# A change to a kernel

A Trainium2 kernel in raw Bass for eight cores. Each change is traced through the code before it is run; then its result is given, and at the end why.

## The inputs

From the reference program:

~~~python
D_MODEL = 1024
BATCH = 8
SEQ = 2048
DEPTH = 1
DEC_BATCH = 128
DEC_SEQ = 4
PAST_LEN = 16384
PAGE_SIZE = 128
D_MIX = D_MODEL
D_POOL = D_MIX // 2
D_CONV = D_MIX - D_POOL
POOL_WINDOWS = (2, 4, 8, 16)
N_POOL_GROUPS = len(POOL_WINDOWS)
POOL_GC = D_POOL // N_POOL_GROUPS
POOL_BUF = max(POOL_WINDOWS) - 1
N_CONV_HEADS = 8
CONV_HEAD_DIM = D_CONV // N_CONV_HEADS
CONV_W = 3
D_FF = 2816
D_IN_PROJ = D_POOL + 3 * D_CONV
RMS_EPS = 1e-6
kernel_name = 'hybrid_pool_shortconv_convffn_step'
def setup_inputs(seed: int = 0) -> dict:
    key = jax.random.key(seed)
    ks = jax.random.split(key, 24)
    f32 = jnp.float32
    nrm = lambda k, s, sc: jax.random.normal(k, s, f32) * sc
    return {
        'x_prompt': nrm(ks[0], (BATCH, SEQ, D_MODEL), 1.0),
        'x_sample': nrm(ks[1], (DEC_BATCH, DEC_SEQ, D_MODEL), 1.0),
        'state_pool': nrm(ks[2], (DEPTH, DEC_BATCH, POOL_BUF, D_POOL), 1.0),
        'state_conv': nrm(ks[3], (DEPTH, DEC_BATCH, CONV_W - 1, D_CONV), 1.0),
        'state_ffn': nrm(ks[4], (DEPTH, DEC_BATCH, CONV_W - 1, 2 * D_FF), 1.0),
        'c_prompt': nrm(ks[5], (BATCH, D_MODEL), 1.0),
        'c_sample': nrm(ks[6], (DEC_BATCH, D_MODEL), 1.0),
        'w_ada': nrm(ks[7], (DEPTH, D_MODEL, 6 * D_MODEL), 0.02),
        'b_ada': nrm(ks[8], (DEPTH, 6 * D_MODEL), 0.02),
        'g_pre_mix': 1.0 + nrm(ks[9], (DEPTH, D_MODEL), 0.05),
        'g_post_mix': 1.0 + nrm(ks[10], (DEPTH, D_MODEL), 0.05),
        'g_pre_ffn': 1.0 + nrm(ks[11], (DEPTH, D_MODEL), 0.05),
        'g_post_ffn': 1.0 + nrm(ks[12], (DEPTH, D_MODEL), 0.05),
        'w_in': nrm(ks[13], (DEPTH, D_MODEL, D_IN_PROJ), D_MODEL ** -0.5),
        'pool_w': nrm(ks[14], (DEPTH, N_POOL_GROUPS, POOL_GC, POOL_GC), POOL_GC ** -0.5),
        'pool_scale': 1.0 + nrm(ks[15], (DEPTH, D_POOL), 0.1),
        'conv_w': nrm(ks[16], (DEPTH, CONV_W, D_CONV), CONV_W ** -0.5),
        'w_out': nrm(ks[17], (DEPTH, D_MIX, D_MODEL), D_MIX ** -0.5),
        'ffn_w_up': nrm(ks[18], (DEPTH, D_MODEL, 2 * D_FF), D_MODEL ** -0.5),
        'ffn_conv_w': nrm(ks[19], (DEPTH, CONV_W, 2 * D_FF), CONV_W ** -0.5),
        'ffn_w_down': nrm(ks[20], (DEPTH, D_FF, D_MODEL), D_FF ** -0.5),
    }
~~~

## The kernel

This version passes the check below. Parts that the changes do not touch are left out, as marked.

~~~python
import numpy as np
from contextlib import ExitStack
import concourse.bass as bass
import concourse.mybir as mybir
from concourse.bass_utils import run_bass_kernel_spmd
F32 = mybir.dt.float32
BF16 = mybir.dt.bfloat16
AF = mybir.ActivationFunctionType
ALU = mybir.AluOpType
NCORES = 8
D = 1024
KC = 8
T = 2048
NS = 16
DS = 4
TS = NS * DS
NTOK = T + TS
DFF = 2816
NPAIR = 22
NCH = 44
EPS = 1e-6
WIN = (2, 4, 8, 16)
PB = 15
NV = 196
V_GPRE = 0
V_GFFN = 8
V_BADA = 16
V_PSC = 48
V_CW = 52
V_FW = 64
LAT = 0.2
SLACK = 0.25
DMA_US_PER_BYTE = 1.0 / 332e3
DMA_LEAD = 3.5
class Region:
    __slots__ = ("name", "w", "r")
    def __init__(self, name=""):
        self.name = name
        self.w = None
        self.r = []
    def alias(self, olds):
        for o in olds:
            if o.w is not None:
                self.r.append(o.w)
            self.r.extend(o.r)
class Sem:
    __slots__ = ("h", "count")
    def __init__(self, h):
        self.h = h
        self.count = 0
class Op:
    __slots__ = ("eng", "fn", "deps", "order", "sig", "need", "dma", "sem", "n", "idx", "cost", "nbytes", "start", "fin")
def _free(ap):
    n = 1
    for s in ap.shape[1:]:
        n *= s
    return n
class Gauge:
    def __init__(self, eng):
        self.eng = eng
        self.us = 0.0
        self.nbytes = 0
    def matmul(self, out, lhsT, rhs, start=True, stop=True):
        n = _free(rhs)
        self.us += max(0.06, 0.00042 * n) if n > 64 else 0.05
    def transpose(self, out, in_, ident):
        self.us += 0.17 if in_.dtype == F32 else 0.085
    def activation(self, out=None, in_=None, func=None, bias=None, scale=None, accum_out=None):
        self.us += 0.2 + 0.0008 * _free(in_) + (0.2 if accum_out is not None else 0.0) + (0.1 if scale is not None else 0.0)
    def _vec(self, out, base, rate):
        n = _free(out)
        if self.eng == "pool":
            self.us += 0.1 + 0.0023 * n
        else:
            self.us += base + rate * n
    def tensor_tensor(self, out, a, b, op):
        self._vec(out, 0.15, 0.00105)
    def scalar_tensor_tensor(self, out, a, s, b, op0, op1):
        self._vec(out, 0.21, 0.00105)
    def tensor_scalar(self, out, a, s1, s2, op0, op1=None):
        self._vec(out, 0.17, 0.0006)
    def tensor_copy(self, out, a):
        self._vec(out, 0.1, 0.0006)
    def reciprocal(self, out, a):
        self._vec(out, 0.16, 0.001)
    def memset(self, out, v):
        self._vec(out, 0.06, 0.0004)
    def dma_start(self, out=None, in_=None):
        self.us += 0.9 if self.eng == "pool" else 0.06
        n = 4
        for s in in_.shape:
            n *= s
        self.nbytes += n
class Sched:
    ENGS = ("pe", "act", "dve", "pool", "sp")
    def __init__(self):
        self.ops = {e: [] for e in self.ENGS}
        self.all = []
        self.last_pool_dma = None
        self.last_sem = {}
    def _mk(self, eng, fn, reads, writes, deps):
        o = Op()
        o.eng = eng
# ... lines 104 to 128 left out
        o.deps = d
# ... lines 130 to 135 left out
        return o
    def op(self, eng, fn, reads=(), writes=(), deps=()):
        return self._mk(eng, fn, reads, writes, deps)
    def dma(self, eng, fn, sem, n, reads=(), writes=(), deps=()):
        o = self._mk(eng, fn, reads, writes, deps)
        o.dma = True
# ... lines 142 to 166 left out
        def admit(o):
            t = 0.0
            for x in o.deps:
                t = max(t, x.fin + LAT)
            for x in o.order:
                t = max(t, x.start + (x.cost if not x.dma else 0.0))
            ready[o] = t
            cand[o.eng].append(o)
# ... lines 175 to 210 left out
    def finalize(self, esems):
        self.arrange()
        for o in self.all:
            for d in o.deps:
                d.need = True
        for e in self.ENGS:
            cnt = 0
            for o in self.ops[e]:
                if o.need and not o.dma:
                    cnt += 1
                    o.sig = (esems[e], cnt)
# ... lines 222 to 242 left out
def chain(K, eng, fns, reads, writes):
    o = None
    for f in fns:
        o = K.op(eng, f, reads=reads, writes=writes)
    return o
def mm_group(out_ap, lhs_list, rhs_list):
    def fn(e):
        n = len(lhs_list)
        inst = None
        for i in range(n):
            inst = e.matmul(out_ap, lhs_list[i], rhs_list[i], start=(i == 0), stop=(i == n - 1))
        return inst
    return fn
def mm_part(out_ap, lhs_list, rhs_list, first, last):
    def fn(e):
        n = len(lhs_list)
        inst = None
        for i in range(n):
            inst = e.matmul(out_ap, lhs_list[i], rhs_list[i], start=(first and i == 0), stop=(last and i == n - 1))
        return inst
    return fn
def tr_group(outs, ins, ident):
    def fn(e):
        inst = None
        for o, i in zip(outs, ins):
            inst = e.transpose(o, i, ident)
        return inst
    return fn
def build_program():
    nc = bass.Bass("TRN2", target_bir_lowering=False)
    es = ExitStack()
    def din(name, shape):
        return nc.dram_tensor(name, list(shape), F32, kind="ExternalInput").ap()
    def dout(name, shape):
        return nc.dram_tensor(name, list(shape), F32, kind="ExternalOutput").ap()
# ... lines 278 to 293 left out
    y_d = dout("y", [NTOK, D])
# ... lines 295 to 299 left out
    ARENA_BYTES = 207 * 1024
    arena = es.enter_context(nc.sbuf_tensor("arena", [128, ARENA_BYTES // 2], BF16))
# ... lines 302 to 322 left out
    def overlap(lo, hi, olds):
        return [r for ap, regs in olds if place[id(ap)][0] < hi and lo < place[id(ap)][1] for r in regs]
    VECS = alloc([128, NV], F32)
    VD = alloc([128, 16], F32)
    CTS = alloc([128, KC, 18], F32)
    SC = alloc([128, KC, 18], BF16)
    REP = alloc([128, KC, 192], BF16)
# ... lines 330 to 333 left out
    IDB = alloc([128, 128], BF16)
    STAT = alloc([128, 8, 20], F32)
    INVC = alloc([128, 4, 16], F32)
    HALO = alloc([128, NCH, 2], F32)
    CORR = alloc([128, NCH, 2], F32)
    EPSB = alloc([128, 1], F32)
    NPC = alloc([128, 4, PB + 2], F32)
    RING_N = 4
    ring_off = cur[0]
    RING = [alloc([128, KC, 256], BF16) for _ in range(RING_N)]
# ... lines 344 to 348 left out
    NXT = 4
    XT = [alloc([128, D], F32) for _ in range(NXT)]
    TMP = alloc([128, D], F32)
    IDF = TMP[:, 0:128]
# ... lines 353 to 361 left out
    WINP = alloc([128, KC, 512], BF16)
    WINJ = [alloc([128, KC, 384], BF16) for _ in range(4)]
    x_off = cur[0]
    HB = [alloc([128, KC, 512], BF16) for _ in range(2)]
    HS = alloc([128, KC, TS], BF16)
    POOLW = alloc([128, 4, 128], BF16)
    VW = 528
    VB = [alloc([128, VW], F32) for _ in range(4)]
    TT_ = [alloc([128, VW], F32) for _ in range(2)]
    SBW = NS * (PB + DS)
    TP = [alloc([128, SBW], F32) for _ in range(2)]
    QB = [alloc([128, 514], F32) for _ in range(4)]
    XC = alloc([128, 512], F32)
    ACC = alloc([128, 512], F32)
    DB = [alloc([128, 512], BF16) for _ in range(2)]
    VS = alloc([128, 4, NS, PB + DS], F32)
    QS = alloc([128, 4, NS, 2 + DS], F32)
    XCS = alloc([128, TS], F32)
    ACCS = alloc([128, TS], F32)
    DBS = alloc([128, 4, TS], BF16)
# ... lines 382 to 384 left out
    WOUT = alloc([128, KC, D], BF16)
    BY = [alloc([128, KC, 512], BF16) for _ in range(2)] + [BY2]
    y_end = cur[0]
    cur[0] = x_end
    PADA = [alloc([128, KC, 256], BF16) for _ in range(8)]
    assert cur[0] <= y_end
    cur[0] = y_end
    BYS = alloc([128, KC, TS], BF16)
# ... lines 393 to 396 left out
    XNS = QB[0].bitcast(BF16)[:, 0:D]
# ... lines 398 to 400 left out
    GTP = alloc([128, D], F32)
    GTS = alloc([128, D], F32)
    USB = [alloc([128, 4, NS, 6], F32) for _ in range(2)]
    TSB = [alloc([128, 4, TS], F32) for _ in range(2)]
# ... lines 405 to 408 left out
    GT_ = alloc([128, NPAIR, G2COLS], BF16)
    assert cur[0] <= x_end
    cur[0] = x_end
    WDN = alloc([128, NPAIR, D], BF16)
    ROWB2 = WDN[:, 18:20, :].rearrange("p a n -> p (a n)").bitcast(F32)
    ROWG2 = WDN[:, 20:22, :].rearrange("p a n -> p (a n)").bitcast(F32)
    STF = alloc([128, NCH, 32], F32)
    STFP = alloc([128, NCH, 2], F32)
    print("SBUF bytes/partition: phase1 %d, phase2 %d of %d" % (p1_end, cur[0], ARENA_BYTES))
    PS = es.enter_context(nc.psum_tensor("ps", [128, 8, 512], F32))
    def psb(b):
        return PS[:, b, :].bitcast(BF16)
    def new_sem(name):
        return Sem(es.enter_context(nc.semaphore(name)))
    esems = {e: new_sem("e_" + e) for e in Sched.ENGS}
    K = Sched()
    R = Region
    r_ps = [R("ps%d" % i) for i in range(8)]
    r_ring = [R("ring%d" % i) for i in range(RING_N)]
    s_ring = [new_sem("ring%d" % i) for i in range(RING_N)]
    r_xt = [R("xt%d" % i) for i in range(NXT)]
# ... lines 430 to 432 left out
    r_tmp = R("tmp")
# ... lines 434 to 436 left out
    r_gt1, r_gt = R("gt1"), R("gt")
    r_npc = [R("npc%d" % i) for i in range(8)]
    out_ops = []
# ... lines 440 to 443 left out
    def next_xt():
        assert xt_free, "out of XT slots"
        return xt_free.pop(0)
    def release_xt(i):
        assert i not in xt_free
        xt_free.append(i)
    def next_misc():
        misc_i[0] += 1
        return new_sem("misc%d" % misc_i[0])
    def finish():
# ... lines 454 to 457 left out
            def _(e):
                K.emit("pe", e)
            @block.scalar
            def _(e):
                K.emit("act", e)
            @block.vector
            def _(e):
                K.emit("dve", e)
            @block.gpsimd
            def _(e):
                K.emit("pool", e)
            @block.sync
            def _(e):
                K.emit("sp", e)
        es.close()
        return nc
    def dma1(eng, out_ap, in_ap, reads=(), writes=(), sem=None, deps=()):
        return K.dma(eng, lambda e: [e.dma_start(out=out_ap, in_=in_ap)], sem if sem is not None else next_misc(), 1,
                     reads=reads, writes=writes, deps=deps)
    def flat(ap):
        return ap.rearrange("p k n -> p (k n)")
    def ring_load(src):
        i = ring_i[0] % RING_N
        ring_i[0] += 1
        dma1("pool", flat(RING[i]), src, writes=[r_ring[i]], sem=s_ring[i])
        return i
    def tile_rows(t):
        return (t * 128, 128) if t < 16 else (T, TS)
    ST_SS1, ST_RS1, ST_SSM, ST_RSM, ST_SS2, ST_RS2, ST_SSF, ST_RSF = range(8)
    r_stat = [[R("stat%d_%d" % (k, t)) for t in range(17)] for k in range(8)]
    def rms_act(src_ap, rows, k_ss, k_rs, t, src_regs, junk, r_junk):
        K.op("act", lambda e: e.activation(out=junk, in_=src_ap, func=AF.Square, accum_out=STAT[0:rows, k_ss, t:t + 1]),
             reads=src_regs, writes=[r_stat[k_ss][t], r_junk])
        K.op("act", lambda e: e.activation(out=STAT[0:rows, k_rs, t:t + 1], in_=STAT[0:rows, k_ss, t:t + 1],
                                           func=AF.Sqrt, bias=EPSB[0:rows, :], scale=1.0 / D),
             reads=[r_stat[k_ss][t], r_eps], writes=[r_stat[k_rs][t]])
    def rms_recip(rows, k_rs, t):
        K.op("dve", lambda e: e.reciprocal(STAT[0:rows, k_rs, t:t + 1], STAT[0:rows, k_rs, t:t + 1]),
             reads=[r_stat[k_rs][t]], writes=[r_stat[k_rs][t]])
    def load_x(t, src_d, reads=(), deps=(), eng="sp"):
        r0, rows = tile_rows(t)
        xi = next_xt()
        dma1(eng, XT[xi][0:rows, :], src_d[r0:r0 + rows, :], reads=reads, writes=[r_xt[xi]], sem=s_xt[xi] if eng == "sp" else None, deps=deps)
        return xi
# ... lines 502 to 510 left out
    xload = {}
    def h_load(t, eng="sp"):
        xload[t] = load_x(t, x_d, eng=eng)
    def h_buf(t):
        return (XN2[0], r_xn2[0]) if t == 16 else (XN1[t % 4], r_xn1[t % 4])
    def h_act(t):
        r0, rows = tile_rows(t)
        xi = xload[t]
        xn, r_xn = h_buf(t)
        rms_act(XT[xi][0:rows, :], rows, ST_SS1, ST_RS1, t, [r_xt[xi]], xn[0:rows, :], r_xn)
    def h_dve(t):
        r0, rows = tile_rows(t)
        xi = xload.pop(t)
        xn, r_xn = h_buf(t)
        rms_recip(rows, ST_RS1, t)
        K.op("dve", lambda e: e.tensor_scalar(xn[0:rows, :], XT[xi][0:rows, :], STAT[0:rows, ST_RS1, t:t + 1], None, ALU.mult),
             reads=[r_xt[xi], r_stat[ST_RS1][t]], writes=[r_xn])
        release_xt(xi)
# ... lines 529 to 532 left out
    def ada_src(vec, p):
        k = vec * 4 + p
        if vec < 2:
            return wada1_d[k * 128:(k + 1) * 128, :]
        return wada2_d[(k - 8) * 256:(k - 7) * 256, :].rearrange("(a q) n -> q a n", q=128)
    def ada_load(vec, p, deps=()):
        i = ada_i[0] % 2
        ada_i[0] += 1
        dma1("pool", RING[i].rearrange("p (a k) n -> p a (k n)", k=4), ada_src(vec, p), writes=[r_ring[i]], sem=s_ring[i], deps=deps)
        ada[(vec, p)] = (RING[i], r_ring[i])
# ... lines 543 to 548 left out
    def winj_load(j):
        dma1("pool", flat(WINJ[j]), winj_d[j * 128:(j + 1) * 128, :], writes=[r_win[1 + j]])
    winj_load(0)
    K.op("dve", lambda e: e.memset(EPSB, EPS), writes=[r_eps])
    def _invc(e):
        inst = None
        for g, w in enumerate(WIN):
            for t in range(w - 1):
                inst = e.memset(INVC[:, g, t:t + 1], 1.0 / (t + 1))
            inst = e.memset(INVC[:, g, w - 1:16], 1.0 / w)
        return inst
# ... lines 560 to 562 left out
    def _vd(e):
        e.tensor_scalar(VD[:, 0:8], VECS[:, V_BADA + 8:V_BADA + 16], 1.0, None, ALU.add)
        return e.tensor_scalar(VD[:, 8:16], VECS[:, V_BADA + 24:V_BADA + 32], 1.0, None, ALU.add)
    K.op("dve", _vd, reads=[r_vecs], writes=[r_vd])
    def _rep(e):
        e.tensor_copy(REP[:, :, 0:128], SC[:, :, 0:1].to_broadcast([128, KC, 128]))
        return e.tensor_copy(REP[:, :, 128:192].rearrange("p k (s r) -> p k s r", r=DS),
                             SC[:, :, 1:17].unsqueeze(3).to_broadcast([128, KC, NS, DS]))
# ... lines 571 to 585 left out
    def _z(e):
        inst = None
        for g in range(4):
            inst = e.memset(VB[g][:, 0:16], 0.0)
        for j in range(4):
            inst = e.memset(QB[j][:, 0:2], 0.0)
        for i in range(2):
            inst = e.memset(TP[i], 0.0)
        return inst
# ... lines 595 to 610 left out
    def h_tr(gi, bank, xns, r_xns_):
        outs, ins = [], []
        for kk in range(2):
            for tt in range(4):
                outs.append(psb(bank)[:, kk * 512 + tt * 128:kk * 512 + (tt + 1) * 128])
                ins.append(xns[tt][:, (2 * gi + kk) * 128:(2 * gi + kk + 1) * 128])
        K.op("pe", tr_group(outs, ins, IDB), reads=r_xns_ + [r_idb], writes=[r_ps[bank]])
    def h_ev(gi, bank, eng, GT, ST, r_mod, dst, c0, r_dst):
        def f(e):
            inst = None
            for kk in range(2):
                kc = 2 * gi + kk
                o_, i_ = dst[:, kc, c0:c0 + 512], psb(bank)[:, kk * 512:(kk + 1) * 512]
                if eng == "act":
                    inst = e.activation(out=o_, in_=i_, func=AF.Identity, bias=ST[:, kc, 0:1], scale=GT[:, kc, 0:1])
                else:
                    inst = e.tensor_scalar(o_, i_, GT[:, kc, 0:1], ST[:, kc, 0:1], ALU.mult, ALU.add)
            return inst
        K.op(eng, f, reads=[r_ps[bank]] + r_mod, writes=[r_dst])
    def samp_tr_ev(bank, xn, r_xn, GT, ST, r_mod, dst, c0, r_dst):
        K.op("pe", tr_group([psb(bank)[:, kc * 128:kc * 128 + TS] for kc in range(KC)],
                            [xn[0:TS, kc * 128:(kc + 1) * 128] for kc in range(KC)], IDB[0:TS, 0:TS]),
             reads=[r_xn, r_idb], writes=[r_ps[bank]])
        src = psb(bank).rearrange("p (k n) -> p k n", k=KC)[:, :, 0:TS].rearrange("p k (s r) -> p k s r", r=DS)
        o_ = dst[:, :, c0:c0 + TS].rearrange("p k (s r) -> p k s r", r=DS)
        chain(K, "dve", [lambda e: e.tensor_tensor(o_, src, GT[:, :, 1:17].unsqueeze(3).to_broadcast([128, KC, NS, DS]), ALU.mult),
                         lambda e: e.tensor_tensor(o_, o_, ST[:, :, 1:17].unsqueeze(3).to_broadcast([128, KC, NS, DS]), ALU.add)],
              [r_ps[bank]] + r_mod, [r_dst])
    def h_T(c, gi, bank, eng):
        h_tr(gi, bank, XN1, r_xn1)
        h_ev(gi, bank, eng, G1T, S1T, [r_g1, r_s1], HB[c % 2], 0, r_hb[c % 2][gi])
    def ada_piece(vec, p, bank, dst, r_dst, bcol, gcol):
        wt, r_wt = ada.pop((vec, p))
        def f(e):
            inst = None
            for q in range(2):
                for kc in range(KC):
                    inst = e.matmul(PS[:, bank, q * 18:(q + 1) * 18], wt[:, kc, q * 128:(q + 1) * 128], SC[:, kc, :],
                                    start=(kc == 0), stop=(kc == KC - 1))
            return inst
        op = K.op("pe", f, reads=[r_wt, r_sc], writes=[r_ps[bank]])
        src = PS[:, bank, 0:36].rearrange("p (q s) -> p q s", q=2)[:, :, 0:17]
        d = dst[:, 2 * p:2 * p + 2, :]
        b = (VD if gcol is not None else VECS)[:, bcol + 2 * p:bcol + 2 * p + 2].unsqueeze(2).to_broadcast([128, 2, 17])
        fns = [lambda e: e.tensor_tensor(d, src, b, ALU.add)]
        if gcol is not None:
            g_ = VECS[:, gcol + 2 * p:gcol + 2 * p + 2].unsqueeze(2).to_broadcast([128, 2, 17])
            fns.append(lambda e: e.tensor_tensor(d, d, g_, ALU.mult))
        chain(K, "dve", fns, [r_ps[bank], r_vd, r_vecs], [r_dst])
        return op
    def gate_piece(vec, p, bank, rowb, rowg, r_rows, dstP, dstS, r_dst):
        wt, r_wt = ada.pop((vec, p))
        sl = slice(p * 256, (p + 1) * 256)
        def f(e):
            inst = None
            for (M, m0, n0) in ((128, 0, 0), (TS, 128, 256)):
                for kc in range(KC):
                    inst = e.matmul(PS[0:M, bank, n0:n0 + 256], REP[:, kc, m0:m0 + M], wt[:, kc, :],
                                    start=(kc == 0), stop=(kc == KC - 1))
            return inst
        K.op("pe", f, reads=[r_wt, r_rep], writes=[r_ps[bank]])
        for (M, n0, dst) in ((128, 0, dstP), (TS, 256, dstS)):
            chain(K, "dve", [lambda e, M=M, n0=n0, dst=dst: e.tensor_tensor(dst[0:M, sl], PS[0:M, bank, n0:n0 + 256], rowb[0:M, sl], ALU.add),
                             lambda e, M=M, dst=dst: e.tensor_tensor(dst[0:M, sl], dst[0:M, sl], rowg[0:M, sl], ALU.mult)],
                  [r_ps[bank], r_rows], [r_dst])
    start_banks = [6, 7, 0, 1]
    for gi in range(4):
# ... lines 678 to 682 left out
    for gi in range(4):
        h_ev(gi, start_banks[gi], ("act", "dve")[gi % 2], G1T, S1T, [r_g1, r_s1], HB[0], 0, r_hb[0][gi])
    samp_tr_ev(2, XN2[0], r_xn2[0], G1T, S1T, [r_g1, r_s1], HS, 0, r_hs)
    misc_b = [0]
    misc_set = [[6, 7, 1]]
    def misc_bank():
        misc_b[0] += 1
        return misc_set[0][misc_b[0] % len(misc_set[0])]
    def mm_seq(jobs):
        def f(e):
            inst = None
            for (o_, l_, r_, st, sp_) in jobs:
                inst = e.matmul(o_, l_, r_, start=st, stop=sp_)
            return inst
        return f
    for rr in r_wout + [r for c in range(2) for r in r_by[c]]:
        rr.alias(r_pada)
    def wout_load():
        for hb in range(2):
            dma1("pool", WOUT[:, 4 * hb:4 * hb + 4, :], wout_d[4 * hb * 128:(4 * hb + 4) * 128, :].rearrange("(k q) n -> q k n", q=128),
                 writes=[r_wout[hb]])
        K.dma("pool", lambda e: [e.dma_start(out=ROWB1, in_=rows_d[0:1, :].to_broadcast([128, D])),
                                 e.dma_start(out=ROWG1, in_=rows_d[1:2, :].to_broadcast([128, D]))], next_misc(), 2,
              writes=[r_rows1])
    def proj(c, bank, wt, col0, sbank, scol):
        jobs = []
        for kc in range(KC):
            w = wt[:, kc, col0:col0 + 128]
            jobs.append((PS[:, bank, :], w, HB[c % 2][:, kc, :], kc == 0, kc == KC - 1))
            if sbank is not None:
                jobs.append((PS[:, sbank, scol:scol + TS], w, HS[:, kc, :], kc == 0, kc == KC - 1))
        return jobs
    p_n = [0]
    def P_item(c, g, samp):
        w = WIN[g]
        p_n[0] += 1
        BP = 0 if p_n[0] <= 6 and p_n[0] % 2 == 0 else 5
        sbank = misc_bank() if samp else None
        op = K.op("pe", mm_seq(proj(c, BP, WINP, g * 128, sbank, 0)), reads=[r_win[0]] + r_hb[c % 2] + ([r_hs] if samp else []),
                  writes=[r_ps[BP]] + ([r_ps[sbank]] if samp else []))
        V, rV = VB[g], r_vb[g]
        K.op("act", lambda e: e.activation(out=V[:, 16:528], in_=PS[:, BP, :], func=AF.Copy), reads=[r_ps[BP]], writes=[rV])
        bounds = []
        cur_lo = 16
        scur = 0
        for lev in range(g + 1, 0, -1):
            sh = 1 << (lev - 1)
            bounds.append((sh, max(cur_lo, sh)))
            cur_lo = max(cur_lo - sh, 0)
        bounds.reverse()
        srcb, rsrc = V, rV
        for n_, (sh, lo_) in enumerate(bounds):
            dstb, rdst = TT_[n_ % 2], r_tt[n_ % 2]
            K.op("dve", lambda e, dstb=dstb, srcb=srcb, lo_=lo_, sh=sh: e.tensor_tensor(
                dstb[:, lo_:528], srcb[:, lo_:528], srcb[:, lo_ - sh:528 - sh], ALU.add), reads=[rsrc], writes=[rdst])
            srcb, rsrc = dstb, rdst
        Sw, rSw = srcb, rsrc
        Dt, rD = DB[g % 2], r_db[g % 2]
        fns = [lambda e: e.scalar_tensor_tensor(Dt, Sw[:, 16:528], 1.0 / w, V[:, 16:528], ALU.mult, ALU.subtract)]
        if c == 0:
            fns.append(lambda e: e.tensor_tensor(Sw[:, 16:32], Sw[:, 16:32], INVC[:, g, :], ALU.mult))
            fns.append(lambda e: e.tensor_tensor(Dt[:, 0:16], Sw[:, 16:32], V[:, 16:32], ALU.subtract))
        chain(K, "dve", fns, [rSw, rV, r_invc], [rD, rSw])
        if c < 3:
            K.op("act", lambda e: e.activation(out=V[:, 1:16], in_=V[:, 513:528], func=AF.Copy), reads=[], writes=[rV])
        else:
            K.op("pool", lambda e: e.tensor_copy(NPC[:, g, 0:PB], V[:, 513:528]), reads=[rV], writes=[r_npc[g]])
        if samp:
            v3 = VS[:, g, :, :]
            vf = VS[:, g, :, :].rearrange("p s r -> p (s r)")
            ps3 = PS[:, sbank, 0:TS]
            K.op("act", lambda e: e.activation(out=v3[:, :, PB:PB + DS], in_=ps3.rearrange("p (s r) -> p s r", r=DS),
                                               func=AF.Copy), reads=[r_ps[sbank]], writes=[r_vs[g]])
            srcb, rsrc = vf, r_vs[g]
            for n_ in range(g + 1):
# ... lines 758 to 760 left out
                K.op("dve", lambda e, dstb=dstb, srcb=srcb, lo_=lo_, sh=sh: e.tensor_tensor(
                    dstb[:, lo_:SBW], srcb[:, lo_:SBW], srcb[:, lo_ - sh:SBW - sh], ALU.add), reads=[rsrc], writes=[rdst])
                srcb, rsrc = dstb, rdst
            s3 = srcb.rearrange("p (s r) -> p s r", r=PB + DS)
            K.op("dve", lambda e: e.scalar_tensor_tensor(DBS[:, g, :].rearrange("p (s r) -> p s r", r=DS), s3[:, :, PB:PB + DS],
                                                         1.0 / w, v3[:, :, PB:PB + DS], ALU.mult, ALU.subtract),
                 reads=[rsrc, r_vs[g]], writes=[r_dbs[g]])
        return op
    def PW_item(c, g):
        Dt, rD = DB[g % 2], r_db[g % 2]
        bk = misc_bank()
        op = K.op("pe", mm_group(PS[:, bk, :], [POOLW[:, g, :]], [Dt]), reads=[r_poolw, rD], writes=[r_ps[bk]])
        psc = VECS[:, V_PSC + g:V_PSC + g + 1]
        K.op("act", lambda e: e.activation(out=BY[c % 3][:, g, :], in_=PS[:, bk, :], func=AF.Copy, scale=psc),
             reads=[r_ps[bk], r_vecs], writes=[r_by[c][g]])
        return op
    def PWS_item():
        bs = misc_bank()
        def f(e):
            inst = None
            for g in range(4):
                inst = e.matmul(PS[:, bs, g * TS:(g + 1) * TS], POOLW[:, g, :], DBS[:, g, :], start=True, stop=True)
            return inst
        K.op("pe", f, reads=[r_poolw] + r_dbs, writes=[r_ps[bs]])
        def f_ev(e):
            inst = None
            for g in range(4):
                inst = e.activation(out=BYS[:, g, :], in_=PS[:, bs, g * TS:(g + 1) * TS], func=AF.Copy,
                                    scale=VECS[:, V_PSC + g:V_PSC + g + 1])
            return inst
        K.op("act", f_ev, reads=[r_ps[bs], r_vecs], writes=r_bys[0:4])
    def V_item(c, j, samp):
        bx, bc, bb = 2, 3, 4
        sbank = misc_bank() if samp else None
        for n_, bk in enumerate((bx, bc, bb)):
            K.op("pe", mm_seq(proj(c, bk, WINJ[j], 128 * n_, sbank, 64 * n_)),
                 reads=[r_win[1 + j]] + r_hb[c % 2] + ([r_hs] if samp else []),
                 writes=[r_ps[bk]] + ([r_ps[sbank]] if samp else []))
        w0 = VECS[:, V_CW + 0 * 4 + j:V_CW + 0 * 4 + j + 1]
        w1 = VECS[:, V_CW + 1 * 4 + j:V_CW + 1 * 4 + j + 1]
        w2 = VECS[:, V_CW + 2 * 4 + j:V_CW + 2 * 4 + j + 1]
        Q, rQ = QB[j], r_qb[j]
        K.op("act", lambda e: e.activation(out=XC, in_=PS[:, bx, :], func=AF.Copy), reads=[r_ps[bx]], writes=[r_xc])
        K.op("dve", lambda e: e.tensor_tensor(Q[:, 2:514], PS[:, bc, :], XC, ALU.mult), reads=[r_ps[bc], r_xc], writes=[rQ])
        K.op("act", lambda e: e.activation(out=ACC, in_=Q[:, 2:514], func=AF.Copy, scale=w2), reads=[rQ, r_vecs], writes=[r_acc])
        K.op("dve", lambda e: e.scalar_tensor_tensor(ACC, Q[:, 1:513], w1, ACC, ALU.mult, ALU.add), reads=[rQ, r_vecs], writes=[r_acc])
        K.op("dve", lambda e: e.scalar_tensor_tensor(ACC, Q[:, 0:512], w0, ACC, ALU.mult, ALU.add), reads=[rQ, r_vecs], writes=[r_acc])
        K.op("dve", lambda e: e.tensor_tensor(BY[c % 3][:, 4 + j, :], ACC, PS[:, bb, :], ALU.mult),
             reads=[r_acc, r_ps[bb]], writes=[r_by[c][4 + j]])
        if c < 3:
            K.op("act", lambda e: e.activation(out=Q[:, 0:2], in_=Q[:, 512:514], func=AF.Copy), reads=[], writes=[rQ])
        else:
            K.op("pool", lambda e: e.tensor_copy(NPC[:, j, PB:PB + 2], Q[:, 512:514]), reads=[rQ], writes=[r_npc[4 + j]])
        if samp:
            sb = PS[:, sbank, 0:3 * TS]
            q3 = QS[:, j, :, :]
            a3 = ACCS.rearrange("p (s r) -> p s r", r=DS)
            K.op("act", lambda e: e.activation(out=XCS, in_=sb[:, 0:TS], func=AF.Copy), reads=[r_ps[sbank]], writes=[r_xcs])
            K.op("dve", lambda e: e.tensor_tensor(q3[:, :, 2:6], sb[:, TS:2 * TS].rearrange("p (s r) -> p s r", r=DS),
                                                  XCS.rearrange("p (s r) -> p s r", r=DS), ALU.mult),
                 reads=[r_ps[sbank], r_xcs], writes=[r_qs[j]])
            K.op("act", lambda e: e.activation(out=a3, in_=q3[:, :, 2:2 + DS], func=AF.Copy, scale=w2),
                 reads=[r_qs[j], r_vecs], writes=[r_accs])
            chain(K, "dve", [
                lambda e: e.scalar_tensor_tensor(a3, q3[:, :, 1:1 + DS], w1, a3, ALU.mult, ALU.add),
                lambda e: e.scalar_tensor_tensor(a3, q3[:, :, 0:DS], w0, a3, ALU.mult, ALU.add)], [r_qs[j], r_vecs], [r_accs])
            K.op("dve", lambda e: e.tensor_tensor(BYS[:, 4 + j, :], ACCS, sb[:, 2 * TS:3 * TS], ALU.mult),
                 reads=[r_accs, r_ps[sbank]], writes=[r_bys[4 + j]])
    oload = {}
    r_yd = [R("yd%d" % t) for t in range(17)]
    def O_load(t):
        oload[t] = load_x(t, x_d)
    def post_b1(t, b, xi, k_ss, k_rs, GTt, r_gtt, final):
        r0, rows = tile_rows(t)
        psv = PS[0:rows, b:b + 2, :].rearrange("p a n -> p (a n)")
        rms_act(psv, rows, k_ss, k_rs, t, [r_ps[b], r_ps[b + 1]], TMP[0:rows, :], r_tmp)
        rms_recip(rows, k_rs, t)
        K.op("dve", lambda e: e.scalar_tensor_tensor(TMP[0:rows, :], psv, STAT[0:rows, k_rs, t:t + 1], GTt[0:rows, :],
                                                     ALU.mult, ALU.mult),
             reads=[r_ps[b], r_ps[b + 1], r_stat[k_rs][t], r_gtt], writes=[r_tmp])
        K.op("dve",
             lambda e: e.tensor_tensor(XT[xi][0:rows, :], TMP[0:rows, :], XT[xi][0:rows, :], ALU.add),
             reads=[r_tmp], writes=[r_xt[xi]])
        return dma1("sp", y_d[r0:r0 + rows, :], XT[xi][0:rows, :], reads=[r_xt[xi]], writes=[r_yd[t]], sem=s_o_xt[xi])
    def O_mm(t, b):
        r0, rows = tile_rows(t)
        if t == 16:
            lhs = [BYS[:, kc, :] for kc in range(KC)]
            rr = r_bys
        else:
            lhs = [BY[(t // 4) % 3][:, kc, (t % 4) * 128:(t % 4 + 1) * 128] for kc in range(KC)]
            rr = r_by[t // 4]
        for hb in range(2):
            K.op("pe", mm_group(PS[0:rows, b + hb, :], lhs, [WOUT[:, kc, hb * 512:(hb + 1) * 512] for kc in range(KC)]),
                 reads=rr + r_wout, writes=[r_ps[b + hb]])
        GTt = GT1S if t == 16 else GT1P
        post_b1(t, b, oload[t], ST_SSM, ST_RSM, GTt, r_gt1, False)
    def b2_buf(t):
        return (XNS, r_xns) if t == 16 else (XN2[t % 4], r_xn2[t % 4])
    def b2_act(t):
        r0, rows = tile_rows(t)
        xi = oload[t]
        xn, r_xn = b2_buf(t)
        rms_act(XT[xi][0:rows, :], rows, ST_SS2, ST_RS2, t, [r_xt[xi]], xn[0:rows, :], r_xn)
    def b2_dve(t):
        r0, rows = tile_rows(t)
        xi = oload.pop(t)
        xn, r_xn = b2_buf(t)
        rms_recip(rows, ST_RS2, t)
        K.op("dve", lambda e: e.tensor_scalar(xn[0:rows, :], XT[xi][0:rows, :], STAT[0:rows, ST_RS2, t:t + 1], None, ALU.mult),
             reads=[r_xt[xi], r_stat[ST_RS2][t]], writes=[r_xn])
        release_xt(xi)
    r_h2 = [[R("h2_%d_%d" % (c, k)) for k in range(4)] for c in range(4)]
    r_h2s = R("h2s")
    def h2_T(c, gi, bank, eng):
        h_tr(gi, bank, XN2, r_xn2)
        dst, c0 = (H2A if c < 2 else H2B), (c % 2) * 512
        h_ev(gi, bank, eng, G2T, S2T, [r_g2, r_s2], dst, c0, r_h2[c][gi])
    gate1 = [lambda p=p: gate_piece(2, p, p % 2, ROWB1, ROWG1, r_rows1, GT1P, GT1S, r_gt1) for p in range(4)]
    H2Areg = [r_h2[c][k] for c in range(2) for k in range(4)]
    def h2_all(c):
        for gi in range(4):
            h2_T(c, gi, misc_bank(), "act" if gi < 3 else "dve")
    def o_tile(t, b):
        O_load(t)
        O_mm(t, b)
    def b2(t):
        b2_act(t)
        b2_dve(t)
    later = {}
    def at(n, f):
        later.setdefault(n, []).append(f)
    LAG = 8
    for n in range(16):
# ... lines 895 to 900 left out
        if n == LAG + 5:
            for rr in H2Areg:
                rr.alias([r_rows1])
            h2_all(0)
        if 0 <= n - LAG - 1:
# ... lines 906 to 920 left out
        if c < 3 and s == (3 if c == 0 else 2):
            for gi in range(4):
                h_T(c + 1, gi, misc_bank(), "act" if gi < 3 else "dve")
        if n == 12:
            for rr in r_by[3]:
                rr.alias(r_by[0])
        P_item(c, s, samp)
        V_item(c, s, samp)
# ... lines 929 to 951 left out
    p1x = ([(HB[i], r_hb[i]) for i in range(2)] + [(HS, [r_hs]), (POOLW, [r_poolw])] +
           [(ap, [rr]) for aps, rs in ((VB, r_vb), (TT_, r_tt), (TP, r_tp), (QB, r_qb), (DB, r_db), (XN1, r_xn1)) for ap, rr in zip(aps, rs)] +
           [(XC, [r_xc]), (ACC, [r_acc]), (XCS, [r_xcs]), (ACCS, [r_accs]), (DBS, r_dbs), (VS, r_vs), (QS, r_qs)])
    for rr in [r for c in (2, 3) for r in r_h2[c]] + [r_h2s, r_gt]:
        rr.alias(r_win)
    r_xns.alias(r_qb[0:1] + r_qb[1:2])
    gate2 = [lambda p=p: gate_piece(5, p, 6 + p % 2, ROWB2, ROWG2, r_rows2, GTP, GTS, r_gt) for p in range(4)]
    ffn_wi = {}
    def ffn_load(gi, i):
        if i < NPAIR and (gi, i) not in ffn_wi:
            ffn_wi[(gi, i)] = ring_load(wup_d[i * 128:(i + 1) * 128, :])
    def state_out():
        out_ops.append(dma1("sp", nps_d, VS.rearrange("p a b c -> p (a b c)"), reads=r_vs, deps=[last_pw]))
        out_ops.append(dma1("sp", ncs_d, QS.rearrange("p a b c -> p (a b c)"), reads=r_qs, deps=[last_pw]))
        out_ops.append(dma1("sp", npc_d, flat(NPC), reads=r_npc))
    for i in range(2):
        ffn_load(0, i)
    r_g = [R("g%d" % i) for i in range(NPAIR)]
    r_gs = [R("gs%d" % i) for i in range(NPAIR // 2)]
    r_t2 = [R("t2_%d" % i) for i in range(2 * NT2)]
    r_usb = [R("usb%d" % i) for i in range(2)]
    r_tsb = [R("tsb%d" % i) for i in range(2)]
    p1x.append((QB[0], [r_xns]))
    for ap, rr in zip(TB2, r_t2):
        rr.alias(overlap(place[id(ap)][0], place[id(ap)][1], p1x))
    def g_alias(i):
        lo = place[id(GT_)][0] + i * 2 * G2COLS
        regs = overlap(lo, lo + 2 * G2COLS, p1x)
        r_g[i].alias(regs)
        r_gs[i // 2].alias(regs)
    for rr in r_usb + r_tsb:
        rr.alias(r_win)
    r_halo = [R("halo%d" % ch) for ch in range(NCH)]
    r_corr = R("corr")
    r_stf = R("stf")
    r_stfp = [R("stfp%d" % ch) for ch in range(NCH)]
    r_wdnq = [R("wdn%d" % q) for q in range(4)]
    s_wdnq = [new_sem("wdnq%d" % q) for q in range(4)]
    def p1y():
        for rr in r_wdnq + [r_stf, r_rows2] + r_stfp + r_pada[0:4]:
            rr.alias(r_wout + [r for c in range(4) for r in r_by[c]] + r_bys + [r_gt1] + r_xn2)
    def load_wdn(q):
        i0, i1 = q * 6, min(NPAIR, (q + 1) * 6)
        dma1("pool", flat(WDN[:, i0:i1, :]), wdn_d[:, i0 * D:i1 * D], writes=[r_wdnq[q]], sem=s_wdnq[q])
    def fw_of(kk, c):
        return VECS[:, V_FW + kk * NCH + c:V_FW + kk * NCH + c + 1]
    def corr_compute():
        w0 = VECS[:, V_FW:V_FW + NCH]
        w1 = VECS[:, V_FW + NCH:V_FW + 2 * NCH]
        tmp = TSB[0].rearrange("p c n -> p (c n)")[:, 0:NCH]
        h0, h1 = HALO[:, :, 0], HALO[:, :, 1]
        K.op("pool", lambda e: e.tensor_tensor(CORR[:, :, 1], h1, w0, ALU.mult), reads=r_halo + [r_vecs], writes=[r_corr])
        K.op("pool", lambda e: e.tensor_tensor(CORR[:, :, 0], h0, w0, ALU.mult), reads=r_halo + [r_vecs], writes=[r_corr])
        K.op("pool", lambda e: e.tensor_tensor(tmp, h1, w1, ALU.mult), reads=r_halo + [r_vecs], writes=[r_tsb[0]])
        K.op("pool", lambda e: e.tensor_tensor(CORR[:, :, 0], CORR[:, :, 0], tmp, ALU.add), reads=[r_tsb[0]], writes=[r_corr])
    pair_i = [1]
    def next_pair():
        b = 2 * (pair_i[0] % 3)
        pair_i[0] += 1
        return b
    def ffn_group(gi, hook):
# ... lines 1013 to 1016 left out
        def chunk(i, ab):
# ... lines 1018 to 1022 left out
            bs = 6 + pb % 2
            psv = PS[:, b0:b0 + 2, :].rearrange("p a n -> p (a n)")
            psx = PS[:, bs, q * TS:(q + 1) * TS]
            jobs = []
            for kc in range(KC):
                l_ = RING[wi][:, kc, ab * 128:(ab + 1) * 128]
                st, sp_ = kc == 0, kc == KC - 1
                if samp:
                    jobs.append((psx, l_, Hx[:, kc, 1024:1024 + TS], st, sp_))
                jobs.append((PS[:, b0, :], l_, Hx[:, kc, 0:512], st, sp_))
                jobs.append((PS[:, b0 + 1, :], l_, Hx[:, kc, 512:1024], st, sp_))
            rp = [r_ps[b0], r_ps[b0 + 1]]
            K.op("pe", mm_seq(jobs), reads=[r_ring[wi]] + h2r, writes=rp + ([r_ps[bs]] if samp else []))
            ti = ab * NT2 + i % NT2
            tv, rT = TB2[ti], r_t2[ti]
# ... lines 1038 to 1041 left out
            def f_t0(e):
                e.activation(out=hdst, in_=psv[:, 1022:1024], func=AF.Copy)
                return e.activation(out=tv, in_=psv, func=AF.Copy, scale=fw_of(2, c))
            K.op("act", f_t0, reads=rp + [r_vecs], writes=[rT, r_hd])
            K.op("dve", lambda e: e.scalar_tensor_tensor(tv[:, 1:1024], psv[:, 0:1023], fw_of(1, c), tv[:, 1:1024],
                                                         ALU.mult, ALU.add), reads=rp + [r_vecs], writes=[rT])
            if fix:
                fix.pop(0)()
            K.op("dve", lambda e: e.scalar_tensor_tensor(tv[:, 2:1024], psv[:, 0:1022], fw_of(0, c), tv[:, 2:1024],
                                                         ALU.mult, ALU.add), reads=rp + [r_vecs], writes=[rT])
            if samp:
                def _fix(tv=tv, rT=rT, c=c):
                    K.op("dve", lambda e: e.tensor_tensor(tv[:, 0:2], tv[:, 0:2], CORR[:, c, :], ALU.add),
                         reads=[r_corr], writes=[rT])
                fix.append(_fix)
            return tv, rT
        def gmul(i, ta, rTa, tb, rTb):
            K.op("pool", lambda e: e.tensor_tensor(GT_[:, i, 0:1024], ta, tb, ALU.mult), reads=[rTa, rTb], writes=[r_g[i]])
        def samp_prep(pb):
            us, rus = USB[pb % 2], r_usb[pb % 2]
            K.op("pool", lambda e: e.tensor_copy(us[:, :, :, 0:2], STF[:, 4 * pb:4 * pb + 4, 0:32].rearrange("p c (s r) -> p c s r", r=2)),
                 reads=[r_stf], writes=[rus])
        def samp_evict(pb):
            us, rus = USB[pb % 2], r_usb[pb % 2]
            psx = PS[:, 6 + pb % 2, 0:4 * TS]
            K.op("act", lambda e: e.activation(
                out=us[:, :, :, 2:6], in_=psx.rearrange("p (q s r) -> p q s r", q=4, r=DS), func=AF.Copy),
                reads=[r_ps[6 + pb % 2]], writes=[rus])
        def samp_conv(pb):
            us, rus = USB[pb % 2], r_usb[pb % 2]
            ts, rts = TSB[pb % 2], r_tsb[pb % 2]
            tmp, rtmp = TSB[1 - pb % 2], r_tsb[1 - pb % 2]
            t4 = ts.rearrange("p c (s r) -> p c s r", r=DS)
            tm4 = tmp.rearrange("p c (s r) -> p c s r", r=DS)
            def wv(kk):
                return VECS[:, V_FW + kk * NCH + 4 * pb:V_FW + kk * NCH + 4 * pb + 4].unsqueeze(2).unsqueeze(3).to_broadcast([128, 4, NS, DS])
            K.op("pool", lambda e: e.tensor_tensor(t4, us[:, :, :, 2:6], wv(2), ALU.mult), reads=[rus, r_vecs], writes=[rts])
            for kk in (1, 0):
                K.op("pool", lambda e, kk=kk: e.tensor_tensor(tm4, us[:, :, :, kk:kk + DS], wv(kk), ALU.mult),
                     reads=[rus, r_vecs], writes=[rtmp])
                K.op("pool", lambda e: e.tensor_tensor(ts, ts, tmp, ALU.add), reads=[rtmp], writes=[rts])
            K.op("pool", lambda e: e.tensor_copy(STF[:, 4 * pb:4 * pb + 4, 0:32].rearrange("p c (s r) -> p c s r", r=2), us[:, :, :, 4:6]),
                 reads=[rus], writes=[r_stf])
        def samp_silu(pb):
            ts, rts = TSB[pb % 2], r_tsb[pb % 2]
            tv = ts.rearrange("p (i b) n -> p i b n", b=2)
            K.op("act", lambda e: e.activation(out=tv[:, :, 0, :], in_=tv[:, :, 0, :], func=AF.Silu), reads=[rts], writes=[rts])
            K.op("pool", lambda e: e.tensor_tensor(GT_[:, 2 * pb:2 * pb + 2, 1024:1024 + TS], tv[:, :, 0, :], tv[:, :, 1, :], ALU.mult),
                 reads=[rts], writes=[r_gs[pb]])
        pend = None
        for i in range(NPAIR):
# ... lines 1093 to 1104 left out
            tb, rTb = chunk(i, 1)
            K.op("act", lambda e, ta=ta: e.activation(out=ta, in_=ta, func=AF.Silu), reads=[rTa], writes=[rTa])
            if samp:
                pend = (i, ta, rTa, tb, rTb)
# ... lines 1109 to 1117 left out
        if pend is not None:
            gmul(*pend)
        if samp:
            samp_silu(NPAIR // 2 - 1)
    def hook0(k):
        if k < 2:
            o_tile(10 + k, next_pair())
            b2(9 + k)
        if k == 1:
            for rr in r_ring[2:4]:
                rr.alias(r_by[2])
            for i in range(2, 4):
                ffn_load(0, i)
        if k == 2:
            o_tile(16, next_pair())
            b2(11)
        if k == 3:
            b2(16)
            h2_all(2)
            samp_tr_ev(6, XNS, r_xns, G2T, S2T, [r_g2, r_s2], H2B, 1024, r_h2s)
            state_out()
        if k in (4, 6, 8, 10):
            t = 10 + k // 2
            o_tile(t, next_pair())
            b2(t)
        if k in (13, 14, 15, 16):
            h2_T(3, k - 13, 6 + k % 2, "act")
        i = k // 2
        if k % 2 == 0:
            return
        if i == 8:
            p1y()
            K.dma("sp", lambda e: [e.dma_start(out=ROWB2, in_=rows_d[2:3, :].to_broadcast([128, D])),
                                   e.dma_start(out=ROWG2, in_=rows_d[3:4, :].to_broadcast([128, D]))], next_misc(), 2, writes=[r_rows2])
            dma1("sp", flat(STF), stf_d, writes=[r_stf])
            for p in range(4):
                dma1("pool", PADA[p].rearrange("p (a k) n -> p a (k n)", k=4), ada_src(5, p), writes=[r_pada[p]])
                ada[(5, p)] = (PADA[p], r_pada[p])
        if 9 <= i < 13:
            gate2[i - 9]()
        if i in (13, 14, 16, 18):
            q = (13, 14, 16, 18).index(i)
            r_wdnq[q].alias([r_rows2] + r_pada)
            load_wdn(q)
    tok = {}
    def down_a(t):
        r0, rows = tile_rows(t)
        g0 = (t % 8) * 128 if t < 16 else 1024
        b = next_pair()
        cuts = [0, NPAIR // 2, NPAIR - 1, NPAIR]
        for n in range(3):
            i0, i1 = cuts[n], cuts[n + 1]
            rg = r_gs[i0 // 2:(i1 + 1) // 2] if t == 16 else r_g[i0:i1]
            for hb in range(2):
                K.op("pe", mm_part(PS[0:rows, b + hb, :], [GT_[:, i, g0:g0 + rows] for i in range(i0, i1)],
                                   [WDN[:, i, hb * 512:(hb + 1) * 512] for i in range(i0, i1)], n == 0, n == 2),
                     reads=rg + (r_wdnq[0:2] if n == 0 else r_wdnq[2:4]), writes=[r_ps[b + hb]])
        tok[t] = (b, load_x(t, y_d, reads=[r_yd[t]]))
    def down_b(t):
        b, xi = tok.pop(t)
        out_ops.append(post_b1(t, b, xi, ST_SSF, ST_RSF, GTS if t == 16 else GTP, r_gt, True))
        release_xt(xi)
    o_tile(8, next_pair())
    b2(7)
    h2_all(1)
    o_tile(9, next_pair())
    b2(8)
    ffn_group(0, hook0)
    corr_compute()
    for i in range(4):
        ffn_load(1, i)
    for t in range(9):
        if t < 8:
            down_a(t)
        if t >= 1:
            down_b(t - 1)
    ffn_group(1, lambda k: None)
    out_ops.append(dma1("sp", nfs_d, flat(STF), reads=[r_stf]))
    out_ops.append(dma1("sp", nfp_d, flat(STFP), reads=r_stfp))
    for t in range(8, 18):
        if t < 17:
            down_a(t)
        if t >= 9:
            down_b(t - 1)
    return finish()
_NC_CACHE = {}
def _fm(v, n):
    return np.ascontiguousarray(np.asarray(v, np.float32).reshape(n, 128).T)
def kernel(x_prompt, x_sample, state_pool, state_conv, state_ffn, c_prompt, c_sample,
           w_ada, b_ada, g_pre_mix, g_post_mix, g_pre_ffn, g_post_ffn, w_in, pool_w,
           pool_scale, conv_w, w_out, ffn_w_up, ffn_conv_w, ffn_w_down):
    f = lambda a: np.ascontiguousarray(np.asarray(a, dtype=np.float32))
    x_prompt, x_sample = f(x_prompt), f(x_sample)
    state_pool, state_conv, state_ffn = f(state_pool)[0], f(state_conv)[0], f(state_ffn)[0]
    c_prompt, c_sample = f(c_prompt), f(c_sample)
    b_ada_ = f(b_ada)[0]
    conv_w_ = f(conv_w)[0]
    fcw = f(ffn_conv_w)[0]
    perm = np.concatenate([np.arange(128) + 128 * (ab * NPAIR + i) for i in range(NPAIR) for ab in range(2)])
    pin = np.concatenate([np.arange(512)] + [np.arange(128) + 512 + 512 * k + 128 * j for j in range(4) for k in (0, 2, 1)])
    inv = np.argsort(perm)
    fcw = fcw[:, perm]
    w_up_ = np.ascontiguousarray(f(ffn_w_up)[0][:, perm])
    state_ffn = state_ffn[:, :, perm]
    def cmaj(a, pad):
        s_, r_, f_ = a.shape
        a = a.reshape(s_, r_, f_ // 128, 128).transpose(3, 2, 0, 1)
        a = np.concatenate([a, np.zeros(a.shape[:3] + (pad,), np.float32)], axis=3) if pad else a
        return np.ascontiguousarray(a.reshape(128, -1))
    def rmaj(a):
        return np.ascontiguousarray(a.reshape(a.shape[0], a.shape[1], -1).transpose(2, 1, 0).reshape(-1, a.shape[1] * 128))
    vecs = np.concatenate([
        _fm(f(g_pre_mix)[0], 8), _fm(f(g_pre_ffn)[0], 8),
        _fm(b_ada_[0:D], 8), _fm(b_ada_[D:2 * D], 8), _fm(b_ada_[3 * D:4 * D], 8), _fm(b_ada_[4 * D:5 * D], 8),
        _fm(f(pool_scale)[0], 4),
        _fm(conv_w_[0], 4), _fm(conv_w_[1], 4), _fm(conv_w_[2], 4),
        _fm(fcw[0], NCH), _fm(fcw[1], NCH), _fm(fcw[2], NCH)], axis=1)
    assert vecs.shape == (128, NV)
    rows = np.stack([b_ada_[2 * D:3 * D], f(g_post_mix)[0], b_ada_[5 * D:6 * D], f(g_post_ffn)[0]], axis=0)
    def pmaj(w, n):
        k, m = w.shape
        return np.ascontiguousarray(w.reshape(k // 128, 128, m // n, n).transpose(2, 1, 0, 3).reshape(m // n * 128, k // 128 * n))
    w_in_ = f(w_in)[0][:, pin]
    shared = {
        "w_ada1": pmaj(f(w_ada)[0][:, 0:2 * D], 256),
# ... lines 1243 to 1249 left out
    for i in range(NCORES):
# ... lines 1251 to 1256 left out
        m["st_ffn"] = cmaj(state_ffn[sl], 0)
        in_maps.append(m)
    if "nc" not in _NC_CACHE:
        _NC_CACHE["nc"] = build_program()
    nc = _NC_CACHE["nc"]
    res = run_bass_kernel_spmd(nc, in_maps, core_ids=list(range(NCORES)))
    rs = res.results
    y_p = np.stack([rs[i]["y"][0:T] for i in range(NCORES)], axis=0)
    y_s = np.concatenate([rs[i]["y"][T:NTOK].reshape(NS, DS, D) for i in range(NCORES)], axis=0)
    npc = [rs[i]["npc"].reshape(128, 4, PB + 2) for i in range(NCORES)]
    npp = np.stack([rmaj(a[:, :, 0:PB]) for a in npc], axis=0)[None]
    ncp = np.stack([rmaj(a[:, :, PB:PB + 2]) for a in npc], axis=0)[None]
    nfp = np.stack([rmaj(rs[i]["nfp"].reshape(128, NCH, 2)) for i in range(NCORES)], axis=0)[:, :, inv][None]
    nps = np.concatenate([rmaj(rs[i]["nps"].reshape(128, 4, NS, PB + DS)[:, :, :, DS:]).reshape(NS, PB, 512) for i in range(NCORES)], axis=0)[None]
    ncs = np.concatenate([rmaj(rs[i]["ncs"].reshape(128, 4, NS, 2 + DS)[:, :, :, DS:]).reshape(NS, 2, 512) for i in range(NCORES)], axis=0)[None]
    nfs = np.concatenate([rmaj(rs[i]["nfs"].reshape(128, NCH, 32)).reshape(NS, 2, 2 * DFF) for i in range(NCORES)], axis=0)[:, :, inv][None]
    return tuple(np.ascontiguousarray(a.astype(np.float32)) for a in (y_p, y_s, npp, ncp, nfp, nps, ncs, nfs))
~~~

## The check

Each version is built for the chip and then run in the instruction-level simulator with its race detector on. The run must end, and the outputs must be finite and agree with the reference within bounds. A version can fail by a data race, a semaphore race, a deadlock, NaN or inf, wrong values, a read of memory that it has not written, or a refusal by the build. The simulator fills memory that was never written with NaN and refuses most reads of bytes that still belong to an earlier tile.

## Change 1, to the kernel above

~~~diff
--- before.py
+++ after.py
@@ -1160,21 +1160,52 @@
             r_wdnq[q].alias([r_rows2] + r_pada)
             load_wdn(q)
     tok = {}
+    JUNK = USB[0].rearrange("p a s r -> p (a s r)").bitcast(BF16)[:, 0:512]
+    r_junk = R("junk")
     def down_a(t):
         r0, rows = tile_rows(t)
         g0 = (t % 8) * 128 if t < 16 else 1024
         b = next_pair()
         cuts = [0, NPAIR // 2, NPAIR - 1, NPAIR]
-        for n in range(3):
+        steps = [(n, hb) for n in range(3) for hb in range(2)] if t < 16 else [(n, hb) for hb in range(2) for n in range(3)]
+        for n, hb in steps:
             i0, i1 = cuts[n], cuts[n + 1]
             rg = r_gs[i0 // 2:(i1 + 1) // 2] if t == 16 else r_g[i0:i1]
-            for hb in range(2):
-                K.op("pe", mm_part(PS[0:rows, b + hb, :], [GT_[:, i, g0:g0 + rows] for i in range(i0, i1)],
-                                   [WDN[:, i, hb * 512:(hb + 1) * 512] for i in range(i0, i1)], n == 0, n == 2),
-                     reads=rg + (r_wdnq[0:2] if n == 0 else r_wdnq[2:4]), writes=[r_ps[b + hb]])
+            K.op("pe", mm_part(PS[0:rows, b + hb, :], [GT_[:, i, g0:g0 + rows] for i in range(i0, i1)],
+                               [WDN[:, i, hb * 512:(hb + 1) * 512] for i in range(i0, i1)], n == 0, n == 2),
+                 reads=rg + (r_wdnq[0:2] if n == 0 else r_wdnq[2:4]), writes=[r_ps[b + hb]])
         tok[t] = (b, load_x(t, y_d, reads=[r_yd[t]]))
+    def last_b(t, b, xi):
+        r0, rows = tile_rows(t)
+        ps = [PS[0:rows, b + hb, :] for hb in range(2)]
+        tm = [TMP[0:rows, hb * 512:(hb + 1) * 512] for hb in range(2)]
+        xx = [XT[xi][0:rows, hb * 512:(hb + 1) * 512] for hb in range(2)]
+        ss = [STAT[0:rows, k, 17 + hb:18 + hb] for k, hb in ((ST_SSF, 0), (ST_SSF, 1))]
+        bb, rs = STAT[0:rows, ST_RSF, 17:18], STAT[0:rows, ST_RSF, t:t + 1]
+        r_ss = [R("lss%d" % hb) for hb in range(2)]
+        r_bb, r_lrs = R("lbb"), R("lrs")
+        r_lt = [R("lt%d" % hb) for hb in range(2)]
+        r_lx = [R("lx%d" % hb) for hb in range(2)]
+        for hb in range(2):
+            r_lt[hb].alias([r_tmp])
+            r_lx[hb].w = r_xt[xi].w
+            sq = K.op("act", lambda e, hb=hb: e.activation(out=JUNK[0:rows, :], in_=ps[hb], func=AF.Square, accum_out=ss[hb]),
+                 reads=[r_ps[b + hb]], writes=[r_ss[hb], r_junk])
+            K.op("dve", lambda e, hb=hb: e.tensor_tensor(tm[hb], ps[hb], GTS[0:rows, hb * 512:(hb + 1) * 512], ALU.mult),
+                 reads=[r_ps[b + hb], r_gt], writes=[r_lt[hb]], deps=[sq])
+            if hb == 0:
+                K.op("dve", lambda e: e.tensor_scalar(bb, ss[0], 1.0 / D, EPS, ALU.mult, ALU.add), reads=[r_ss[0]], writes=[r_bb])
+        K.op("act", lambda e: e.activation(out=rs, in_=ss[1], func=AF.Sqrt, bias=bb, scale=1.0 / D), reads=[r_ss[1], r_bb], writes=[r_lrs])
+        K.op("dve", lambda e: e.reciprocal(rs, rs), reads=[r_lrs], writes=[r_lrs])
+        for hb in range(2):
+            K.op("dve", lambda e, hb=hb: e.scalar_tensor_tensor(xx[hb], tm[hb], rs, xx[hb], ALU.mult, ALU.add),
+                 reads=[r_lrs, r_lt[hb]], writes=[r_lx[hb]])
+            out_ops.append(dma1("sp", y_d[r0:r0 + rows, hb * 512:(hb + 1) * 512], xx[hb], reads=[r_lx[hb]]))
     def down_b(t):
         b, xi = tok.pop(t)
+        if t == 16:
+            last_b(t, b, xi)
+            return
         out_ops.append(post_b1(t, b, xi, ST_SSF, ST_RSF, GTS if t == 16 else GTP, r_gt, True))
         release_xt(xi)
     o_tile(8, next_pair())
@@ -1194,6 +1225,7 @@
     ffn_group(1, lambda k: None)
     out_ops.append(dma1("sp", nfs_d, flat(STF), reads=[r_stf]))
     out_ops.append(dma1("sp", nfp_d, flat(STFP), reads=r_stfp))
+    r_junk.alias(r_usb)
     for t in range(8, 18):
         if t < 17:
             down_a(t)
~~~

### Trace

1. The diff, hunk by hunk.
 - `JUNK` is a bf16 view of `USB[0]`, and `r_junk` is a new region.
 - `down_a` keeps its matmuls but orders them through `steps`. Tile 16 runs all of bank `b` and then all of bank `b+1`.
 - `last_b` is new. It touches both banks, `TMP`, `XT[xi]` and `GTS` by halves, `STAT` columns 16, 17 and 18, five kinds of new region, and two DMAs on new semaphores.
 - `down_b(16)` goes to `last_b` and returns without `release_xt`.
 - `r_junk.alias(r_usb)` is placed before the last loop.

2. `steps` for t < 16 is (0,0),(0,1),(1,0),(1,1),(2,0),(2,1), the old nesting exactly. For t = 16 it is (0,0),(1,0),(2,0),(0,1),(1,1),(2,1). Cuts are 0, 11, 21, 22. In each bank the start flag falls only on the first matmul of n = 0, and the stop flag on the last of n = 2. The skill's PSUM page says that a first matmul clears bits of its own 2 KiB bank only. Bank `b+1` opening its group after bank `b` closed therefore harms neither sum. The `r_gs` slices for t = 16 are 0:6, 5:11 and 10:11, covering all eleven entries. `mm_part` receives evaluated lists, so no late binding arises.

3. Could `arrange` swap the n steps of one bank? Each step has `writes=[r_ps[b + hb]]`, so they form a write chain on one region, as before. The body of `arrange` is partly left out; the printed part honours `deps` and `order`.

4. Size of `JUNK`: `USB[0]` is [128, 4, 16, 6] fp32, which is 384 words or 1536 bytes. As bf16 that is 768 elements, and 0:512 fits. Merging contiguous dims and then applying a bitcast is also the form of `ROWB2`. A bf16 Square output in SBUF with an fp32 `accum_out` has legal operands, and nobody reads the junk.

5. Does someone still use `USB[0]` when `JUNK` is written? Its users name `r_usb`: `samp_prep`, `samp_evict` and `samp_conv`, all within `ffn_group`. The alias runs after `ffn_group(1, ...)` and before `down_b(16)` at t = 17, so `r_junk.r` holds the last writer and readers of both buffers when the first Square is recorded. The second Square writes `r_junk` again. `alloc` advances from `GTS` through `USB` and `TSB` to `GT_`, ahead of `x_end`. `WDN` starts at `x_end`, so no later phase-2 buffer covers `USB`.

6. PSUM accesses by half. The Square of half 0 reads bank `b` after the n = 2 matmul there, while PE may still fill bank `b+1`; that is a different bank. DVE's multiply reads bank `b` too, and the PSUM page warns that two reads by ACT and DVE of one bank collide. Nothing in the regions orders two readers, so is there a conflict? `deps=[sq]` makes the multiply wait for that Square. ACT then moves to bank `b+1` while DVE reads bank `b`, and the second multiply again waits for its own Square. The banks of t = 15 are another pair, since `next_pair` cycles over 0, 2, 4.

7. `TMP`. `post_b1(15)` ends with a write of `r_tmp` by the scaling op and a read by the residual add. `r_lt[hb].alias([r_tmp])` is called within `last_b`, after those were recorded, so both halves wait for both. The earlier Square into `TMP` comes before the scaling op through the same region. No later op uses `r_tmp`.

8. The statistic. `ss[0]` is `STAT[0:64, ST_SSF, 17:18]` and `ss[1]` is column 18. `bb` is `ST_RSF` column 17 and `rs` is `ST_RSF` column 16. The width is 20 and the printed tile indices stop at 16, so these cells are free. `bb` = ss0/1024 + EPS, and the Sqrt computes sqrt(ss1/1024 + bb), the full mean square plus EPS with EPS counted once. The reciprocal follows.

9. Who orders the statistic's reads? `bb` reads `r_ss[0]`. Sqrt reads `r_ss[1]` and `r_bb`. The reciprocal reads `r_lrs`, and the final op reads `r_lrs`. The skill's VectorE page warns that a same-engine scalar operand is read stale without a wait. The reciprocal-to-scalar pair is that case, and the ACT sum feeding Sqrt is similar. Both are declared region dependencies of the kind `rms_act` and `rms_recip` use, and `finalize` sets `need` on every dep with no engine test. The wait itself lies in `emit`, left out.

10. Residual. `r_lx[hb].w = r_xt[xi].w` copies the load recorded in `down_a(16)`. Between that load and `last_b`, only `down_b(15)` runs, on another slot because 16's slot is not free. The final op writes `r_lx[hb]`, so it takes the load as a dependency, the same form as the add in `post_b1` with `writes=[r_xt[xi]]`. It computes (ps·GTS)·rs + x, which equals the old (ps·rs)·GTS + x up to rounding. `GTS` has `r_gt` among the reads.

11. Does dropping `writes=[r_yd[t]]` let the store overtake the load of the same y rows? The store reads `r_lx[hb]`, whose writer waited for the load's completion, and that load itself named `r_yd[16]` after the first store. The chain old store, load, DVE, new store is closed by semaphores. The two stores touch columns 0:512 and 512:1024. While half 0 is being sent, DVE writes only half 1.

12. Semaphores. Each store gets a fresh one from `next_misc`, so no shared counts arise. The printed misc uses come to a few dozen beside about twenty named ones, below the 256 on the core, of which some are reserved. Both stores enter `out_ops`; how `finish` drains them is left out. The unreleased XT slot matters to nobody, as t = 16 makes the last load.

13. Closures and operands. `hb=hb` is bound in every loop lambda that outlives its trip, and the others use only fixed locals. Argument positions match `Gauge`. DVE has one PSUM input in the multiply, which is legal, and the SBUF slices start at partition 0. `r_junk` inside `rms_act` is its own parameter, not shadowed wrongly.

14. Weighing. No fault was found. The riskiest new access is the paired ACT and DVE read of one bank, closed by `deps=[sq]`; next is the y reload against the half stores, closed by `r_lx[hb].w = r_xt[xi].w`. The remaining doubt sits in unprinted `_mk` and `emit`. The forecast is that the version passes.

Verdict before the run: it passes the check (chance of passing: 92 in 100).

### Result

The version passed the check.

## Why change 1 passed

A near version failed with a data race:

~~~text
PsumBankConflict: PSUM bank conflict (core 0): DVE READ(ps) and the earlier Activation READ(ps) both use PSUM bank 0, partitions 0-31, and nothing orders them: the earlier instruction is Activation instruction #530 and engine DVE is only synchronized with Activation instructions through #529.
Prior Instruction I-5620 : ACT Activation out=[dt.bfloat16@arena_set+44000:[[105984, 64], [1, 512]], dt.float32@arena_set+1945:[[52992, 64], [1, 1]]] in=[dt.float32@ps_set:[[4096, 64], [1, 512]], 0, 1, 0] func=ActivationFunctionType.Square  update:S[e_act]++1
[cut]
~~~

From that version to this one:

~~~diff
--- before.py
+++ after.py
@@ -1190,8 +1190,8 @@
             r_lt[hb].alias([r_tmp])
             r_lx[hb].w = r_xt[xi].w
-            K.op("act", lambda e, hb=hb: e.activation(out=JUNK[0:rows, :], in_=ps[hb], func=AF.Square, accum_out=ss[hb]),
+            sq = K.op("act", lambda e, hb=hb: e.activation(out=JUNK[0:rows, :], in_=ps[hb], func=AF.Square, accum_out=ss[hb]),
                  reads=[r_ps[b + hb]], writes=[r_ss[hb], r_junk])
             K.op("dve", lambda e, hb=hb: e.tensor_tensor(tm[hb], ps[hb], GTS[0:rows, hb * 512:(hb + 1) * 512], ALU.mult),
-                 reads=[r_ps[b + hb], r_gt], writes=[r_lt[hb]])
+                 reads=[r_ps[b + hb], r_gt], writes=[r_lt[hb]], deps=[sq])
             if hb == 0:
                 K.op("dve", lambda e: e.tensor_scalar(bb, ss[0], 1.0 / D, EPS, ALU.mult, ALU.add), reads=[r_ss[0]], writes=[r_bb])
~~~

The easiest place to break is the pair of readers that `last_b` puts on each bank. The Square on ACT and the multiply by `GTS` on DVE both take `ps[hb]`. Both declare it as `reads=[r_ps[b + hb]]`, so the regions give no edge between them, and they write different regions. In this version `sq = K.op("act", ...)` keeps the Square and `deps=[sq]` makes the multiply of the same half wait for it.

The near version lacks exactly those two pieces. Its message names ACT instruction #530, I-5620, a Square over 64 partitions and 512 columns at offset 0 of `ps`, against a DVE read of bank 0. DVE was synchronized only through #529, one short of that Square. The DVE side is cut; it is likely the multiply for `hb` = 0.

The message supplies the rule that two engines' reads of one bank must be ordered. The PSUM page says the same for the chip, per bank and 32-partition quadrant, reads against reads included.

The next Square may overlap the first multiply, but it reads bank `b+1`. The old `post_b1` needed no explicit edge: its scaling op reads `r_stat[k_rs][t]`, which follows the Square through Sqrt and reciprocal. Multiplying by `GTS` before the statistic is known removed that chain.

The trace in hindsight. The forecast was right. Step 6 decided it: it saw that two readers of one region get no edge and closed the pair with `deps=[sq]`, which is the line the near version lacks.

Step 3 rested on `arrange`, step 5 on `alloc`, step 9 on `_mk` and `emit`, and step 12 on `finish`, each left out in whole or in part. The simulator's pass settles, for its own rules, that the waits for the statistic, the `JUNK` placement, the half stores after the reload and the final drain are accepted. It settles nothing about the chip, where this version was not run.

To carry over. When a change moves one engine's PSUM read ahead of the statistic that used to order it after another engine's read of the same bank, check for an explicit dependency between the two reads, since a region that both only read gives none.
